# A change to a kernel

A Trainium2 kernel in raw Bass. Each change is traced through the code before it is run; then its result is given, and at the end why.

## The inputs

From the reference program:

~~~python
D_MODEL = 1024
BATCH = 1
SEQ = 256
DEPTH = 1
CHUNK = 64
SG_BLOCK = 128
A_WIDTH = 1024
A_GROUPS = 8
A_GROUP_DIM = A_WIDTH // A_GROUPS
B_WIDTH = 1024
B_GROUPS = 8
CONV_WIDTH = 3
D_FF = 4 * D_MODEL
N_BRANCHES = 2
EPS = 1e-6
IN_COLS = 2 * A_WIDTH + 3 * B_WIDTH + N_BRANCHES * D_MODEL
D_MIX = D_MODEL
D_MLSTM = D_MIX // 2
D_MOBA = D_MIX - D_MLSTM
MLSTM_HEADS = 4
MLSTM_HEAD_DIM = D_MLSTM // MLSTM_HEADS
MLSTM_CHUNK = 64
CONV_WIDTH_2 = 4
MOBA_HEADS = 8
MOBA_HEAD_DIM = D_MOBA // MOBA_HEADS
MOBA_BLOCK = 256
MOBA_TOPK = 3
MOBA_Q_CHUNK = 32
N_GROUPS = 4
EXPERTS_PER_GROUP = 8
N_EXPERTS = N_GROUPS * EXPERTS_PER_GROUP
EXPERT_TOPK = 2
D_EXPERT = 512
MOE_ROW_BLOCK = 256
IN_COLS_2 = 4 * D_MLSTM + 2 * MLSTM_HEADS + 3 * D_MOBA
_drawn_inputs = setup_inputs
def setup_inputs(seed=0):
    out = dict(first_inputs(seed))
    for name, value in second_inputs(seed + 1).items():
        if name != "x":
            out[name + "_2"] = value
    return out
def setup_inputs(seed=0):
    import zlib
    import numpy as np
    out = dict(_drawn_inputs(seed))
    spreads = {}
    factors = {'b_gate': 8.0,
     'b_ada_2': 2.906,
     'g_norm1_2': 8.0,
     'b_conv_2': 8.0,
     'g_mlstm_head_2': 8.0,
     'g_norm2_2': 5.031,
     'b_router_group_2': 8.0,
     'b_router_expert_2': 8.0,
     'g_final_2': 2.86}
    for name, (base, spread) in spreads.items():
        noise = np.random.default_rng([zlib.crc32(name.encode()), seed]).standard_normal(out[name].shape)
        drawn = base * np.exp(spread * noise) if base else spread * noise
        out[name] = __import__('jax').numpy.asarray(drawn.astype(out[name].dtype))
    for name, factor in factors.items():
        out[name] = (out[name] * factor).astype(out[name].dtype)
    return out
~~~

## The kernel

This version passes the check below. Parts that the changes do not touch are left out, as marked.

~~~python
import numpy as np
import concourse.bass as bass
from concourse import mybir
DT = mybir.dt
F32 = DT.float32
F32R = DT.float32r
I32 = DT.int32
ACT = mybir.ActivationFunctionType
ALU = mybir.AluOpType
AX = mybir.AxisListType.X
EPS = 1e-6
D = 1024
BIG = 1.0e30
FAR = 4096.0
NE = 32
# ... lines 16 to 56 left out
        self.raw, self.before = raw, before
# ... lines 58 to 64 left out
class Kit:
    def __init__(self, nc, A, out):
        self.A, self.out, self.nc = A, out, nc
        self.S = Sems(nc)
        self.bank = [nc.alloc_psum_tensor(f"bank{i}", [128, 512], F32) for i in range(8)]
        base = 16512
# ... lines 71 to 99 left out
        self.rs = small("rs", [128, 2, 16])
# ... lines 101 to 114 left out
        self.bgb = slot("bgb", 9, [128, 2048])
# ... lines 116 to 118 left out
        self.nfb = slot("nfb", 10, [128, 1024], F32, 4096)
# ... lines 120 to 175 left out
        self.GU = slot("GU", 1, [128, 512])
        self.SG = slot("SG", 1, [128, 4, SLOTS], F32, 2048)
        self.HT = slot("HT", 1, [128, 4, SLOTS], F32, 3072)
        self.YS = slot("YS", 1, [128, 512], F32, 4096)
        self.YH = slot("YH", 11, [128, 512], F32R)
        self.YL = slot("YL", 11, [128, 512], F32R, 6144)
        self.PP = [slot("PP0", 11, [128, 2, 4, SLOTS], F32R, 2048), slot("PP1", 1, [128, 2, 4, SLOTS], F32R, 6144)]
        self.PT = [slot(f"PT{k}", 10, [128, 256], F32R, 1024 * k) for k in range(4)]
        self.gfb = slot("gfb", 10, [128, 1024], F32, 4096)
        self.sqx = slot("sqx", 3, [128, 2, 1024])
        self.fin = slot("fin", 4, [128, 2, 1024])
# ... lines 187 to 189 left out
    def C(self, n, lo=0, hi=None, rows=slice(0, 128)):
        return self.cst[rows, CST[n] + lo:CST[n] + (CW[n] if hi is None else hi)]
    def V(self, n, k, rows=slice(0, 128)):
        return self.vec[rows, VEC[n] + k:VEC[n] + k + 1]
    def stat(self, k, n=1):
        return self.st[:, k:k + n]
    def order_weights(self):
        A, self.halves, self.of, n_ada = self.A, [], {"mm": [], "ada": []}, [0]
# ... lines 198 to 244 left out
        def expert(j, w, hf, src):
            self.half_of[j, w, hf] = len(self.experts)
            self.experts.append((src, j))
        def fixed(e, w, hf):
            expert(e, w, hf, A[("w_expert_gate_2", "w_expert_up_2", "w_expert_down_2")[w]][e, hf])
        def moving(j, w, hf):
            a = A[("w_expert_gate_2", "w_expert_up_2", "w_expert_down_2")[w]]
# ... lines 252 to 261 stand in the diff
                    one(j - 1, 2, 0)
                    one(j - 1, 2, 1)
            self.n_static = self.n_static or len(self.experts)
        self.mm = self.of["mm"]
    def expert_buffers(self, slot, base):
        S, n_mm = self.S, len(self.mm)
# ... lines 268 to 271 left out
        for r in (*range(RAW // 2, RAW), None, *range(RAW // 2)):
            if r is None:
# ... lines 274 to 284 left out
        buffer(slot("es8", 8, [128, 2048]), "es8", 0, ("route_mm", 1))
        buffer(slot("es0", 0, [128, 2048]), "es0", 0, ("kept", 1), ("tl", 2))
    def acc(self, g):
# ... lines 288 to 293 stand in the diff
        _, sem, before, _ = self.ebuf[i % len(self.ebuf)]
        return sem, before + 16 * (i // len(self.ebuf) + 1)
    def place_psum(self):
        S, self.at, self.before = self.S, {}, {}
        freed = [None] * 8
        def use(name, *places):
            self.at[name] = [self.bank[b] for b, _, _ in places]
            self.before[name] = [freed[b] for b, _, _ in places if freed[b] is not None]
            for b, sem, value in places:
                freed[b] = (S[sem], value)
# ... lines 304 to 407 left out
        for k in range(4):
            use(f"moe{k}", (4 + k, "fin", k + 1))
        def block_uses(base, n):
            p0 = base // 4
            for q in range(4):
# ... lines 413 to 424 stand in the diff
                    use("over", (2, "count", 1))
                if j < base + n:
                    use(f"turn{j}", (3, "pt", 4 * j + 4))
                if j > base:
                    use(f"hid{j - 1}", (2, "hf", j))
                if j < base + n and 4 * p < base + n:
                    use(f"gat{p}_{q}", ((j + 1) % 2, f"xt{q % 2}", 4 * p + q // 2 * 2 + 2))
# ... lines 432 to 437 stand in the diff
    def free(use):
        for sem, value in K.before[use]:
            e.wait_ge(sem, value)
    def turn(use, src, k):
# ... lines 442 to 465 left out
    def dense_half(n, xh, xl, hf, banks, start, stop, ready=None):
        s = n % RING
        for c in range(4):
            k = 4 * hf + c
# ... lines 470 to 484 left out
    def dense(use, n, xh, xl, ready=None, mid=None):
# ... lines 486 to 490 left out
    def dense_turned(use, n, xh, xl, ready=None, mid=None, each=None):
        free(use)
        b = K.at[use]
        for hf in range(2):
            s = (n + hf) % RING
            for c in range(4):
                k = 4 * hf + c
                part("hi", n + hf, c)
                if ready:
                    e.wait_ge(S["x_hi"], ready(k))
                for q in range(4):
# ... lines 502 to 504 left out
                    e.matmul(o, w_h, xh[:, k, :], start=k == 0 and q % 2 == 0, stop=False, skip_group_check=True)
                    if ready and q == 0:
                        e.wait_ge(S["x_lo"], ready(k))
                    e.matmul(o, w_h, xl[:, k, :], start=False, stop=False, skip_group_check=True)
                    if q == 0:
                        part("lo", n + hf, c)
                    m = e.matmul(o, w_l, xh[:, k, :], start=False, stop=k == 7, skip_group_check=True)
# ... lines 512 to 514 left out
            if hf == 0 and mid:
# ... lines 516 to 529 left out
    dense("V1", 2, K.hh, K.hl)
    dense("U0", 4, K.hh, K.hl)
    dense("U1", 6, K.hh, K.hl)
# ... lines 533 to 539 stand in the diff
            for g in range(4):
                o = 128 * (4 * q + g)
                m = e.matmul(b[:, 128 * g:128 * g + 128], K.ws[:, 4 * q + g, :], K.vt[:, t, o:o + 128], start=True,
# ... lines 543 to 549 left out
    def turn_a(q):
        e.wait_ge(S["a"], 16)
        for k in (2 * q, 2 * q + 1):
            turn(f"aT{k}", K.ut, k)
# ... lines 554 to 557 left out
    def turn_z(q):
        e.wait_ge(S["zt"], 4)
        for k in (2 * q, 2 * q + 1):
            turn(f"zT{k}", K.zt, k)
# ... lines 562 to 564 left out
    def turn_b():
        e.wait_ge(S["bt"], 4)
        for k in range(4):
            turn(f"bT{k}", K.bt, k)
# ... lines 569 to 575 left out
    def turn_m(q):
        e.wait_ge(S["m"], 2 * q + 2)
        for k in (2 * q, 2 * q + 1):
            turn(f"mT{k}", K.ga, k)
# ... lines 580 to 583 left out
    def turn_f(q):
        e.wait_ge(S["x"], X_AT["1"] + 2 * q + 2)
        for k in (2 * q, 2 * q + 1):
            turn(f"fT{k}", K.x, k)
    dense("wo0", 36, K.mh, K.ml, (lambda k: SPLIT["m"] + k // 2 + 1), last_m)
    dense("wo1", 38, K.mh, K.ml, mid=lambda: turn_f(0))
    def ff2_half(p, hf, n, ts, qs=(0, 1)):
# ... lines 591 to 593 left out
        for c in range(2):
            f = 2 * hf + c
            for t in ts:
                for which, lhs in ((0, K.zh), (1, K.zl)):
                    a = lhs[p % 2][:, f, 128 * t:128 * t + 128]
                    for q in qs:
                        o = b[2 * t + q][:, :]
                        r = slice(1024 * c + 512 * q, 1024 * c + 512 * q + 512)
# ... lines 602 to 652 left out
    def stay_busy(n, use, w=512):
        free(use)
        for _ in range(n):
            e.matmul(K.at[use][0][:, 0:w], C("ident"), K.cst[:, 0:w], start=True, stop=True)
# ... lines 657 to 805 left out
    def route(t, g):
# ... lines 807 to 813 left out
        for c in range(4 * g, 4 * g + 4):
            m = e.matmul(K.at["route"][0][:, 36 * t:36 * t + 36], K.h2T[:, c, 128 * t:128 * t + 128], K.wrs[:, c, :],
                         start=c == 0 and t == 0, stop=c == 7 and t == 1, skip_group_check=True)
        if t and g:
            m.then_inc(S["route_mm"], 1)
    def keep_x(t, q):
        free(f"moe{2 * t + q}")
        return e.matmul(K.at[f"moe{2 * t + q}"][0][:, :], C("ident"), K.x[:, t, 512 * q:512 * q + 512], start=True,
                        stop=False, skip_group_check=True)
# ... lines 823 to 833 left out
    stay_busy(1, "warm")
    turn_x(1, 1)
    stay_busy(1, "warm", 256)
# ... lines 837 to 841 left out
    stay_busy(3, "warm")
# ... lines 843 to 846 left out
    e.matmul(b[:, 0:64], C("lt"), MK.rearrange("p t n -> p (t n)"), start=True, stop=False, skip_group_check=True)
    e.matmul(b[:, 32:64], C("ones"), MK[:, 0, :], start=False, stop=True, skip_group_check=True).then_inc(S["route_mm"], 1)
    stay_busy(2, "warm")
    def blocks(base, n, weight):
        def gather(p, q):
# ... lines 852 to 854 left out
            for c in range(2):
                o = 128 * (2 * q + c)
                for i, (src, t) in enumerate(((K.th, 0), (K.th, 1), (K.tl, 0), (K.tl, 1))):
                    m = e.matmul(b[:, 256 * c:256 * c + 256].rearrange("p (x s) -> p x s", x=4), src[:, t, o:o + 128],
                                 K.PP[p % 2][:, t, :, :], start=i == 0, stop=i == 3, skip_group_check=True)
            m.then_inc(S["gat"], 1)
        def turn_p(j):
            k = j // 4 % 2
            free(f"turn{j}")
# ... lines 864 to 866 left out
            b = K.at[f"turn{j}"][0]
# ... lines 868 to 873 left out
        def gate_up(j, hf):
            b = K.at[f"gu{j}"][0]
            if hf == 0:
                free(f"gu{j}")
            halves = [K.half_of[j, w, hf] for w in range(2)]
            e.wait_ge(*K.loaded(halves[0]))
            e.wait_ge(*K.loaded(halves[1]))
            for c in range(4):
                k = 4 * hf + c
# ... lines 883 to 889 left out
        def middle(j):
            free(f"hid{j}")
            e.wait_ge(S["GU"], j + 1)
            for f in range(4):
                m = e.transpose(K.at[f"hid{j}"][0][:, 128 * f:128 * f + 128], K.GU[:, 128 * f:128 * f + 128],
                                C("ident"))
            m.then_inc(S["hid_mm"], 1)
        def down(j):
            free(f"down{j}")
            e.wait_ge(S["hf"], j + 1)
            b = K.at[f"down{j}"][0]
            for hf in range(2):
                i = K.half_of[j, 2, hf]
                e.wait_ge(*K.loaded(i))
                for c in range(2):
                    for q in range(2):
                        m = e.matmul(b[64 * q:64 * q + 64, :], K.HT[:, 2 * hf + c, :],
                                     K.weights(i)[:, 1024 * c + 512 * q:1024 * c + 512 * q + 512],
                                     start=hf == 0 and c == 0, stop=hf == 1 and c == 1)
# ... lines 909 to 921 stand in the diff
        for j in range(base, base + n - 1):
            gate_up(j, 0)
# ... lines 924 to 930 left out
            if j > base:
                middle(j - 1)
# ... lines 933 to 935 left out
                combine(j - 2)
            gate_up(j, 1)
# ... lines 938 to 951 stand in the diff
    blocks(0, NE, lambda t, j: K.tab[:, 0, t, j:j + 1])
    e.wait_ge(S["ovf"], 1)
    count = e.value_load(K.ovf[0:1, 0:1], min_val=0, max_val=NOV - 1)
    with e.If(count > 0):
        e.wait_ge(S["cn"], COUNTED + 89)
        blocks(NE, NOV, lambda t, j: K.ow[:, t, j:j + 1])
def act_program(e, K):
    S, raw, whi, bank, V, stat = K.S, K.raw, K.whi, K.bank, K.V, K.stat
    def hi(n):
# ... lines 961 to 964 left out
        e.activation(whi[n % RING][:, :], raw[h.raw][:, :], ACT.Copy).then_inc(S["hi"], 1)
    def hi_piece(n, c):
        h, o = K.mm[n], slice(512 * c, 512 * c + 512)
# ... lines 968 to 970 left out
        e.activation(whi[n % RING][:, o], raw[h.raw][:, o], ACT.Copy).then_inc(S["hi" if c == 3 else "hi_p"], 1)
    def two(b):
        return b[:, :].rearrange("p (c t) -> p c t", c=2)
    def squares(src, k, junk):
        e.activation(junk, src, ACT.Square, accum_out=stat(k)).then_inc(S["sq"], 1)
    def root(nth, k, w=2):
        e.wait_ge(S["ms"], nth)
        e.activation(stat(k, w), stat(k, w), ACT.Sqrt).then_inc(S["sd"], 1)
    def ada_cols_in(g):
        n = 4 if g < 4 else 16
        e.wait_ge(S["ada_c"], min(g, 4) + 1)
        e.activation(K.ada_cols[:, 4 * min(g, 4):4 * min(g, 4) + n], K.at[f"adac{g}"][0][:, 0:n],
                     ACT.Copy).then_inc(S["ada_cols"], 1)
    def ada_rows_in(g):
        if g < 10:
            k = g % 2
            e.wait_ge(S["ada_r"], ROWS[g])
            e.activation(K.gate1b[:, 512 * k:512 * k + 512], K.at[f"adar{g}"][0][:, :],
                         ACT.Copy).then_inc(S["ada_rows"], 1)
        else:
            e.wait_ge(S["ada_r"], 3)
            e.activation(K.gate2q[:, :], K.at["adar10"][0][:, :], ACT.Copy).then_inc(S["ada_rows"], 1)
    e.wait_ge(S["l_vec"], 16)
    e.activation(K.sc[:, :], K.vec[:, VEC["c"]:VEC["c"] + 8], ACT.Silu).then_inc(S["silu_c"], 1)
    for q in range(8):
# ... lines 996 to 998 left out
        e.activation(K.hh[:, q, :], K.at[f"xT{q % 4}"][0][:, 256 * (q // 4):256 * (q // 4) + 256], ACT.Copy,
                     scale=V("g_mix", q)).then_inc(S["x_hi"], 1)
# ... lines 1001 to 1009 left out
    root(1, 0)
    def leave(use, p, dst, o, fn, done, scaled=True):
        e.wait_ge(S["used"], 2 * p + 2)
        for t in range(2):
            d = dst[:, t, o:o + 512]
            if scaled:
                e.activation(d, K.at[use][t][:, :], fn, scale=stat(t)).then_inc(S[done], 1)
# ... lines 1017 to 1019 left out
    e.wait_ge(S["rs"], 1)
# ... lines 1021 to 1028 left out
    root(2, 8)
# ... lines 1030 to 1036 left out
    leave("cg0", 4, K.cgt, 0, ACT.Copy, "cgt")
# ... lines 1038 to 1040 left out
    leave("cg1", 5, K.cgt, 512, ACT.Copy, "cgt")
    hi(14)
    def a_hi(q):
        e.wait_ge(S["vn"], 2)
        for k in (2 * q, 2 * q + 1):
            e.wait_ge(S["turned"], TURNED["a"] + k + 1)
            e.activation(K.ah[:, 2 * k:2 * k + 2, :], two(K.at[f"aT{k}"][0]), ACT.Copy).then_inc(S["x_hi"], 1)
# ... lines 1048 to 1054 left out
    def conv(q):
        for k in (2 * q, 2 * q + 1):
            e.wait_ge(S["turned"], TURNED["z"] + k + 1)
            e.activation(K.zT[:, 2 * k:2 * k + 2, :], two(K.at[f"zT{k}"][0]), ACT.Copy).then_inc(S["zT"], 1)
        e.wait_ge(S["zT"], 2 * q + 2)
        e.wait_ge(S["zt"], 4)
        for c in range(4 * q, 4 * q + 4):
            e.activation(K.y[:, c, :], K.zT[:, c, :], ACT.Copy, scale=V("conv", 16 + c)).then_inc(S["conv0"], 1)
# ... lines 1063 to 1066 left out
    leave("bg0", 8, K.bt, 0, ACT.Copy, "bt")
    hi(21)
    leave("bg1", 9, K.bt, 512, ACT.Copy, "bt")
    hi(22)
    e.wait_ge(S["mixa"], 4)
    for k in range(4):
        e.wait_ge(S["cT"], k + 1)
        e.activation(K.ch[:, 2 * k:2 * k + 2, :], K.y[:, 2 * k:2 * k + 2, :], ACT.Copy).then_inc(S["x_hi"], 1)
# ... lines 1075 to 1100 left out
    def m_hi(q):
        e.wait_ge(S["used"], 28)
        for k in (2 * q, 2 * q + 1):
            e.wait_ge(S["turned"], TURNED["m"] + k + 1)
            e.activation(K.mh[:, 2 * k:2 * k + 2, :], two(K.at[f"mT{k}"][0]), ACT.Copy).then_inc(S["x_hi"], 1)
# ... lines 1106 to 1115 left out
    def f_hi(q):
        e.wait_ge(S["used"], 36)
        for k in (2 * q, 2 * q + 1):
            e.wait_ge(S["turned"], TURNED["f"] + k + 1)
            for c in range(2):
                e.activation(K.fh[:, 2 * k + c, :], K.at[f"fT{k}"][0][:, 256 * c:256 * c + 256], ACT.Copy,
                             scale=V("g_ff", 2 * k + c)).then_inc(S["x_hi"], 1)
    f_hi(0)
    hi(41)
    for t in range(2):
        e.wait_ge(S["x"], X_AT["1"] + t + 3)
        e.wait_ge(S["sq"], 5 + t)
# ... lines 1128 to 1132 left out
    for g in range(8):
# ... lines 1134 to 1141 left out
        for k in range(2):
            e.wait_ge(S["zsq"], 2 * g + k + 1)
            e.activation(K.zh[g % 2][:, 2 * k:2 * k + 2, :], K.zz[g % 2][:, 2 * k:2 * k + 2, :],
                         ACT.Copy).then_inc(S["zh"], 1)
# ... lines 1146 to 1149 left out
    for t in range(2):
        for n in range(2):
            i = 2 * t + n
            e.wait_ge(S["x"], X_AT["2"] + i + 1)
            e.wait_ge(S["sq"], 8 + 2 * i)
            squares(K.x[:, t, 512 * n:512 * n + 512], 24 + 4 * n + t, K.junk9[:, 512:1024])
            e.wait_ge(S["xg"], i + 1)
            e.wait_ge(S["sq"], 9 + 2 * i)
# ... lines 1158 to 1160 left out
    e.activation(K.Rb[:, :], K.at["Rb"][0][:, 0:256], ACT.Copy).then_inc(S["Rb"], 1)
# ... lines 1162 to 1167 left out
    root(5, 24)
# ... lines 1169 to 1172 left out
    e.wait_ge(S["rs"], 5)
    for t in range(2):
        e.activation(K.x[:, t, :], K.xg[:, t, :], ACT.Copy, scale=stat(24 + t)).then_inc(S["xn"], 1)
    hi(75)
    def leave_turned(use, n, dst, g, done):
        e.wait_ge(S["used"], n)
        for k in range(2):
            o = 4 * g + 2 * k
            e.activation(dst[:, o:o + 2, :], two(K.at[use][k]), ACT.Copy).then_inc(S[done], 1)
# ... lines 1182 to 1190 left out
    e.activation(R["w0"][:, :], R["w0"][:, :], ACT.Exp, scale=-1.0).then_inc(S["E"], 1)
# ... lines 1192 to 1194 left out
    def conv2(c0):
        e.wait_ge(S["gw_s"], 4)
        e.wait_ge(S["qT"], 2 if c0 == 0 else 4)
        for c in range(c0, c0 + 4):
            e.activation(K.qc[:, c, :], K.qT[:, c, :], ACT.Identity, scale=V("conv2", 24 + c),
# ... lines 1200 to 1205 left out
    for s_ in range(2):
        e.wait_ge(S["pen"], 2)
        d = K.ET[:, :, s_, 128 * s_:256]
        e.activation(d, d, ACT.Exp, scale=-1.0).then_inc(S["et_e"], 1)
# ... lines 1210 to 1214 left out
    leave("VA", 40, K.vat, 0, ACT.Copy, "vat", False)
# ... lines 1216 to 1220 left out
    for half in range(2):
        Sx = K.SX[half]
        e.wait_ge(S["mix_mm"], MIX["s"] + half + 1)
        for q in range(2):
            e.activation(Sx[:, 2 * q:2 * q + 2, 128:256],
                         K.at[f"att{half}"][1 + q][:, :].rearrange("p (h s) -> p h s", h=2)[:, :, 0:128],
                         ACT.Copy).then_inc(S["S_a"], 1)
    for half in range(2):
        Sx, k = K.SX[half], 72 + 28 * half
        e.wait_ge(S["mx"], 3 * half + 3)
        for hq in range(4):
            for t, o in ((0, slice(0, 128)), (1, slice(128, 384))):
                e.activation(Sx[:, hq, o], Sx[:, hq, o], ACT.Exp, bias=stat(k + 4 * t + hq), scale=ASC,
                             accum_out=stat(k + 8 + 4 * t + hq)).then_inc(S["exp"], 1)
    leave("VM", 41, K.vmt, 0, ACT.Copy, "vmt", False)
    hi(85)
    def probs_turned(half):
        for hq in (1, 3):
            e.wait_ge(S["pt_mm"], 4 * half + hq + 1)
            e.activation(K.PTt[half][:, hq, :], K.at[f"pt{half}{hq}"][0][:, 0:384], ACT.Copy).then_inc(S["pt_a"], 1)
# ... lines 1241 to 1246 left out
    def mix_hi(k, n):
        e.wait_ge(S["turned"], TURNED["mix"] + n)
        e.activation(K.mxh[:, 2 * k:2 * k + 2, :], two(K.at[f"mxT{k}"][0]), ACT.Copy).then_inc(S["x_hi"], 1)
    def head_hi(t):
        e.wait_ge(S["turned"], TURNED["mix"] + 3 + t)
        e.activation(K.mxh[:, 0:4, 128 * t:128 * t + 128],
                     K.at[f"mxT{t}"][0][:, :].rearrange("p (c s) -> p c s", c=4), ACT.Copy).then_inc(S["x_hi"], 1)
    mix_hi(2, 1)
    mix_hi(3, 2)
    for t in range(2):
        for h in range(4):
            i = 4 * t + h
            e.wait_ge(S["mnum"], i + 1)
            if i:
                e.wait_ge(S["sq"], 16 + i)
            squares(K.mix[:, t, 128 * h:128 * h + 128], 44 + 16 * t + h, K.junk1[:, :])
        root(6 + t, 44 + 16 * t, 4)
# ... lines 1264 to 1267 left out
    def x3_squares(t, g):
        e.wait_ge(S["x"], X_AT["3"] + 2 * t + g + 1)
        if t:
            e.wait_ge(S["sq"], 25 + g)
        e.activation(K.junk4[:, g, :], K.x[:, t, 512 * g:512 * g + 512], ACT.Square, scale=1.0 / 32,
                     accum_out=stat(4 * t + g)).then_inc(S["sq"], 1)
    def turned_x(t, g):
        e.wait_ge(S["turned"], TURNED["x3"] + 2 * t + g + 1)
        e.activation(K.h2T[:, 4 * g:4 * g + 4, 128 * t:128 * t + 128],
                     K.at[f"x3T{t}{g}"][0][:, :].rearrange("p (c s) -> p c s", c=4), ACT.Copy).then_inc(S["h2T_a"], 1)
    def normed(t):
        e.wait_ge(S["rs"], 8 + t)
        e.activation(K.th[:, t, :], K.x[:, t, :], ACT.Copy, scale=stat(4 * t)).then_inc(S["th"], 1)
    x3_squares(0, 0)
    x3_squares(0, 1)
    root(8, 0, 1)
# ... lines 1284 to 1289 left out
    root(9, 4, 1)
    normed(1)
    rs = K.rs
    e.wait_ge(S["rt"], 6)
    e.activation(rs[:, :, 8:12], rs[:, :, 8:12], ACT.Exp).then_inc(S["rx"], 1)
    e.wait_ge(S["rt"], 25)
    e.activation(rs[:, :, 8:9], rs[:, :, 8:9], ACT.Exp).then_inc(S["rx"], 1)
    def blocks(base, n):
        def turned_p(j):
            q, b = j % 4, K.at[f"turn{j}"][0]
# ... lines 1300 to 1306 stand in the diff
                e.activation(K.wsl[r, q:q + 1], b[0:64, 256:257], ACT.Copy).then_inc(S["pt"], 1)
        def gate_up(j):
            e.wait_ge(S["eused"], K.half_of[j, 1, 1] + 1)
            if j:
                e.wait_ge(S["hid_mm"], j)
            e.activation(K.GU[:, :], K.at[f"gu{j}"][0][:, :], ACT.Copy).then_inc(S["GU"], 1)
        def middle(j):
            e.wait_ge(S["hid_mm"], j + 1)
            if j:
                e.wait_ge(S["hf"], j)
            e.activation(K.SG[:, :, :], K.at[f"hid{j}"][0][:, :].rearrange("p (f g s) -> p f g s", f=4, g=2)[:, :, 0, :],
                         ACT.Silu).then_inc(S["silu"], 1)
        def down(j):
            e.wait_ge(S["ys"], j + 1)
            if j:
                e.wait_ge(S["comb"], j)
            e.activation(K.YH[:, :], K.YS[:, :], ACT.Copy).then_inc(S["yh"], 1)
        def gathered(p, q):
# ... lines 1325 to 1327 left out
            for c in range(2):
                k = 2 * q + c
                e.activation(K.XT[p % 2][:, k, :, :],
                             K.at[f"gat{p}_{q}"][0][:, 256 * c:256 * c + 256].rearrange("p (x s) -> p x s", x=4),
                             ACT.Identity, scale=K.a2c[:, k:k + 1],
                             bias=K.ada_cols[:, 16 + k:17 + k]).then_inc(S["xt1"], 1)
# ... lines 1334 to 1351 stand in the diff
                    gathered(j // 4 + 1, j % 4)
                gate_up(j)
        return count
    count = blocks(0, NE)
    with e.If(count > 0):
        blocks(NE, NOV)
        e.wait_ge(S["comb"], NE + NOV)
    e.wait_ge(S["warm"], 2)
    e.activation(stat(32), stat(33), ACT.Sqrt)
# ... lines 1361 to 1369 stand in the diff
    def ada_half():
        h = K.of["ada"][A_SUM[0]]
# ... lines 1372 to 1392 left out
    def lo_piece(n, c):
        h, o = K.mm[n], slice(512 * c, 512 * c + 512)
# ... lines 1395 to 1402 left out
    def inv_rms(nth, k, n, w=2):
        e.tensor_scalar(stat(k, w), stat(k, w), 1.0 / n, EPS, ALU.mult, ALU.add).then_inc(S["ms"], 1)
        e.wait_ge(S["sd"], nth)
        e.reciprocal(stat(k, w), stat(k, w)).then_inc(S["rs"], 1)
# ... lines 1407 to 1419 left out
    e.wait_ge(S["sq"], 2)
# ... lines 1421 to 1423 left out
    lo(5)
    lo(6)
# ... lines 1426 to 1432 stand in the diff
    lo(7)
    lo(8)
# ... lines 1435 to 1456 left out
    def z_out(g):
        e.wait_ge(S["used"], 14 + 2 * g)
        e.wait_ge(S["cgt"], 4)
        for t in range(2):
            o = slice(512 * g, 512 * g + 512)
# ... lines 1462 to 1486 left out
    for k in range(4):
        o = slice(2 * k, 2 * k + 2)
# ... lines 1489 to 1493 left out
    def gate_out(use, p, dst, g, which):
        e.wait_ge(S["used"], 2 * p + 2)
        for t in range(2):
# ... lines 1497 to 1503 stand in the diff
    gate_out("ga1", 11, K.ga, 1, 0)
    lo(26)
# ... lines 1506 to 1512 left out
    def branch_out(use, p, dst, g, sig, done):
        e.wait_ge(S["used"], 2 * p + 2)
        for t in range(2):
            o = slice(512 * g, 512 * g + 512)
# ... lines 1517 to 1540 left out
    def x1_out(g):
        e.wait_ge(S["used"], 38 + 2 * g)
        for t in range(2):
            o = slice(512 * g, 512 * g + 512)
# ... lines 1545 to 1560 left out
    e.wait_ge(S["sq"], 8)
# ... lines 1562 to 1564 left out
    e.wait_ge(S["rs"], 3)
# ... lines 1566 to 1568 left out
    for k in range(2):
        o, i_ = slice(32 * k, 32 * k + 4), slice(4 * k, 4 * k + 4)
# ... lines 1571 to 1574 left out
    for g in range(8):
# ... lines 1576 to 1579 left out
        for k in range(2):
            o = slice(2 * k, 2 * k + 2)
            e.wait_ge(S["relu"], 2 * g + k + 1)
            e.tensor_tensor(z_[:, o, :], z_[:, o, :], z_[:, o, :], ALU.mult).then_inc(S["zsq"], 1)
        for k in range(2):
            o = slice(2 * k, 2 * k + 2)
# ... lines 1586 to 1592 left out
    e.wait_ge(S["ada_cols"], 4)
    e.scalar_tensor_tensor(out=K.a1[:, :], in0=K.ada_cols[:, 8:16], scalar=1.0, in1=K.vec[:, VEC["g1"]:VEC["g1"] + 8],
                           op0=ALU.add, op1=ALU.mult).then_inc(S["a1"], 1)
# ... lines 1596 to 1602 stand in the diff
            o, i = slice(512 * n, 512 * n + 512), 2 * t + n
            if i < 3:
                e.wait_ge(S["ff2"], i + 1)
# ... lines 1606 to 1610 left out
            e.tensor_tensor(K.xg[:, t, o], K.x[:, t, o], K.nfb[:, o], ALU.mult).then_inc(S["xg"], 1)
    e.wait_ge(S["sq"], 16)
# ... lines 1613 to 1619 left out
    e.reciprocal(stat(28, 2), stat(28, 2)).then_inc(S["rs"], 1)
    e.wait_ge(S["rs"], 4)
# ... lines 1622 to 1644 left out
    e.reciprocal(stat(24, 2), stat(24, 2)).then_inc(S["rs"], 1)
# ... lines 1646 to 1651 left out
    e.tensor_scalar(R["i"][:, :], b[0:4, 0:256], V("bg", 0, slice(0, 4)), None, ALU.add).then_inc(S["gate"], 1)
    e.tensor_scalar(R["f"][:, :], b[32:36, 0:256], V("bg", 1, slice(32, 36)), None, ALU.add).then_inc(S["gate"], 1)
# ... lines 1654 to 1689 left out
    for h in range(4):
        e.wait_ge(S["dec_mm"], h + 2)
        for s_ in range(2):
            o = slice(128 * s_, 256)
# ... lines 1694 to 1696 left out
    for s_ in range(2):
        d = K.ET[:, :, s_, 128 * s_:128 * s_ + 128]
        e.tensor_tensor(d, d, C("pen_st").unsqueeze(1).broadcast_to([128, 4, 128]), ALU.add).then_inc(S["pen"], 1)
# ... lines 1700 to 1706 left out
    for half in range(2):
# ... lines 1708 to 1710 left out
        e.tensor_tensor(Sx[:, :, 0:128], b[0][:, :].rearrange("p (h s) -> p h s", h=4),
                        pen.broadcast_to([128, 4, 128]), ALU.add).then_inc(S["S_d"], 1)
        for q in range(2):
            e.wait_ge(S["S_a"], 2 * half + q + 1)
            e.tensor_tensor(Sx[:, 2 * q:2 * q + 2, 256:384],
                            b[1 + q][:, :].rearrange("p (h s) -> p h s", h=2)[:, :, 128:256],
                            pen.broadcast_to([128, 2, 128]), ALU.add).then_inc(S["S_d"], 1)
# ... lines 1718 to 1734 left out
    def probs_turned(half):
        for hq in (0, 2):
# ... lines 1737 to 1739 left out
            e.tensor_copy(K.PTt[half][:, hq, :], K.at[f"pt{half}{hq}"][0][:, 0:384]).then_inc(S["pt_d"], 1)
# ... lines 1741 to 1772 left out
    for t in range(2):
# ... lines 1774 to 1788 left out
        e.wait_ge(S["sq"], 20 + 4 * t)
        inv_rms(6 + t, k + 4, 128, 4)
        e.wait_ge(S["rs"], 6 + t)
# ... lines 1792 to 1815 left out
    def x3_rms(t):
        e.wait_ge(S["sq"], 26 + 2 * t)
# ... lines 1818 to 1820 left out
        e.reciprocal(stat(4 * t), stat(4 * t)).then_inc(S["rs"], 1)
    def normed_lo(t):
        e.wait_ge(S["rs"], 8 + t)
# ... lines 1824 to 1836 left out
    lg, rs = K.lg, K.rs
# ... lines 1838 to 1840 left out
    e.wait_ge(S["rs"], 9)
# ... lines 1842 to 1850 left out
    def wide(ap, n):
        return ap.broadcast_to([128, 2, n])
    def first_max(src, n, top, hot, tmp):
        io = C("iota32", 0, n).unsqueeze(1).broadcast_to([128, 2, n])
# ... lines 1855 to 1857 left out
        step(e.tensor_reduce(rs[:, :, 15:16], tmp, AX, ALU.min))
        step(e.tensor_tensor(hot, io, wide(rs[:, :, 15:16], n), ALU.is_equal))
    G, E_ = lg[:, :, 0:4], lg[:, :, 4:36]
    first_max(G, 4, rs[:, :, 0:1], rs[:, :, 4:8], rs[:, :, 8:12])
    step(e.tensor_tensor(rs[:, :, 8:12], G, wide(rs[:, :, 0:1], 4), ALU.subtract))
    step(e.tensor_scalar(rs[:, :, 4:8], rs[:, :, 4:8], BIG, -BIG, ALU.mult, ALU.add))
    step(e.tensor_tensor(T1.rearrange("p t (g n) -> p t g n", g=4), E_.rearrange("p t (g n) -> p t g n", g=4),
                         rs[:, :, 4:8].unsqueeze(3).broadcast_to([128, 2, 4, 8]), ALU.add))
    first_max(T1, 32, rs[:, :, 2:3], WT, T0)
    step(e.scalar_tensor_tensor(out=T1, in0=WT, scalar=-2 * BIG, in1=T1, op0=ALU.mult, op1=ALU.add))
    first_max(T1, 32, rs[:, :, 3:4], T2, T0)
# ... lines 1869 to 1873 left out
    def weigh(part):
        if part == 0:
            e.wait_ge(S["rx"], 1)
            step(e.tensor_reduce(rs[:, :, 1:2], rs[:, :, 8:12], AX, ALU.add))
            step(e.reciprocal(rs[:, :, 1:2], rs[:, :, 1:2]))
            step(e.tensor_tensor(rs[:, :, 8:9], rs[:, :, 3:4], rs[:, :, 2:3], ALU.subtract))
        else:
            e.wait_ge(S["rx"], 2)
            step(e.tensor_scalar(rs[:, :, 9:10], rs[:, :, 8:9], 1.0, None, ALU.add))
            step(e.reciprocal(rs[:, :, 9:10], rs[:, :, 9:10]))
            step(e.tensor_tensor(rs[:, :, 9:10], rs[:, :, 9:10], rs[:, :, 1:2], ALU.mult))
            step(e.tensor_tensor(rs[:, :, 8:9], rs[:, :, 8:9], rs[:, :, 9:10], ALU.mult))
            step(e.tensor_tensor(WT, WT, wide(rs[:, :, 9:10], 32), ALU.mult))
            step(e.tensor_tensor(T2, T2, wide(rs[:, :, 8:9], 32), ALU.mult))
# ... lines 1888 to 1896 left out
    def count_overflow(j):
# ... lines 1898 to 1916 left out
        elif j == 9 + NOV:
            counted(e.tensor_scalar(cnt[:, 7, 0:NOV], cnt[:, 6, 0:NOV], float(NE - 1), None, ALU.min))
            e.tensor_copy(K.ovf[:, 8:8 + NOV], cnt[:, 7, 0:NOV]).then_inc(S["ovf"], 1)
    io4 = C("iota64").unsqueeze(1).broadcast_to([128, 4, SLOTS])
    def blocks(base, n, rank):
        def one_hots(p):
            if p > 1:
                e.wait_ge(S["turnP"], 4 * p - 4)
            for t in range(2):
                src = rank[:, t, 4 * p - base:4 * p - base + 4].unsqueeze(2).broadcast_to([128, 4, SLOTS])
# ... lines 1927 to 1937 left out
        def middle(j):
            e.wait_ge(S["silu"], j + 1)
            if j:
                e.wait_ge(S["eused"], K.half_of[j - 1, 2, 1] + 1)
            e.tensor_tensor(K.HT[:, :, :], K.SG[:, :, :],
                            K.at[f"hid{j}"][0][:, :].rearrange("p (f g s) -> p f g s", f=4, g=2)[:, :, 1, :],
                            ALU.mult).then_inc(S["hf"], 1)
# ... lines 1945 to 1953 stand in the diff
            if base == 0:
                weigh(k)
            gathered(base // 4, 2 * k)
# ... lines 1957 to 1963 stand in the diff
                down(j - 2)
            if 2 <= j < NE:
                count_overflow(j)
            if base < j <= base + n:
                middle(j - 1)
# ... lines 1969 to 1973 left out
    count = blocks(0, NE, RK)
    with e.If(count > 0):
        assert n_cn[0] == COUNTED
        ok, ow = K.ok, K.ow
        kb = cnt[:, 4, :].unsqueeze(1).broadcast_to([128, 2, 32])
        hot = cnt[:, 5, :].unsqueeze(1).broadcast_to([128, 2, 32])
# ... lines 1980 to 1991 left out
            counted(e.tensor_reduce(ow[:, :, j:j + 1], T1, AX, ALU.add))
        blocks(NE, NOV, ok)
# ... lines 1994 to 2013 stand in the diff
        acc = K.acc(g)
        if g in (10, 11):
# ... lines 2016 to 2028 left out
    e.dma_start(K.ws[0:64, :, :], A["w_sT"][0:64]).then_inc(S["l_ws"], 16)
    e.dma_start(K.ws[64:128, :, 64:128], A["w_sT"][64:128, :, 64:128]).then_inc(S["l_ws"], 16)
# ... lines 2031 to 2039 stand in the diff
    e.dma_start(K.gw[:, :, :],
                A["w_in_2"][0][:, GT:GT + 8].rearrange("(c p) n -> p c n", p=128)).then_inc(S["l_gw"], 16)
# ... lines 2042 to 2047 left out
    e.dma_start(K.ghb[:, :], A["g_mlstm_head_2"].broadcast_to([128, 512])).then_inc(S["l_late"], 16)
    e.dma_start(K.wr[:, :, 0:4], A["w_router_group_2"][0].rearrange("(c p) n -> p c n", p=128)).then_inc(S["l_late"], 16)
    e.dma_start(K.wr[:, :, 4:36], A["w_router_expert_2"][0].rearrange("(c p) n -> p c n", p=128)).then_inc(S["l_late"], 16)
    e.dma_start(K.brb[:, 0:4], A["b_router_group_2"].broadcast_to([128, 4])).then_inc(S["l_late"], 16)
    e.dma_start(K.brb[:, 4:36], A["b_router_expert_2"].broadcast_to([128, 32])).then_inc(S["l_late"], 16)
    e.wait_ge(S["route_mm"], 1)
    e.dma_start(K.gfb[:, :], A["g_final_2"].broadcast_to([128, 1024])).then_inc(S["l_gfb"], 16)
def sp_program(e, K):
    S, A = K.S, K.A
# ... lines 2057 to 2093 left out
    with e.If(count > 0):
        for i in range(K.n_static, len(K.experts)):
            block = K.experts[i][1] - NE
# ... lines 2097 to 2107 stand in the diff
        block.sync(lambda e: sp_program(e, K))
        block.scalar(lambda e: act_program(e, K))
        block.gpsimd(lambda e: pool_program(e, K))
# ... lines 2111 to 2125 left out
_NAMES = ("x", "w_in", "b_gate", "norm_v_g", "w_proj_a", "w_proj_b", "w_out", "w_ff1", "w_ff2", "norm_final_g",
# ... lines 2127 to 2129 left out
def lay_out(inputs):
# ... lines 2131 to 2136 left out
    vecs = np.concatenate([by_part(i["norm_mix_g"]), by_part(i["norm_final_g"]), by_part(i["g_norm2_2"]), by_part(i["norm_ff_g"]), by_part(i["g_norm1_2"]),
# ... lines 2138 to 2140 left out
    for k in ("w_expert_gate_2", "w_expert_up_2", "w_expert_down_2"):
        a = i[k][0]
        a = a.reshape(NE, 2, a.shape[1] // 256, 128, a.shape[2]).transpose(0, 1, 3, 2, 4)
        arrays[k] = np.ascontiguousarray(a.reshape(NE, 2, 128, 2048))
    arrays["norm_final_g"] = arrays["norm_final_g"].reshape(1, -1)
# ... lines 2146 to 2151 left out
    A = {k: nc.dram_tensor(f"in_{k}", a.shape, F32, kind="ExternalInput").ap() for k, a in arrays.items()}
# ... lines 2153 to 2159 left out
    A, out = make(nc, arrays)
# ... lines 2161 to 2163 left out
~~~

## The check

Each version is built for the chip and then run in the instruction-level simulator with its race detector on. The run must end, and the outputs must be finite and agree with the reference within bounds. A version can fail by a data race, a semaphore race, a deadlock, NaN or inf, wrong values, a read of memory that it has not written, or a refusal by the build. The simulator fills memory that was never written with NaN and refuses most reads of bytes that still belong to an earlier tile. The race detector takes semaphore waits and drains, with what follows from them, as order. Queue order serves between TensorE's matmuls and transposes, except in the row-tile case below; on another engine it does not order a compute instruction's write after an earlier compute instruction's read, whatever the distance. It also counts as data races, when nothing orders them, two engines on one PSUM bank and 32-partition quadrant, reads included; two matmuls from different row tiles of one tiling mode into one bank and quadrant; and two Pool instructions in which different Q7 cores both read or both write the same 16 partitions, the cores being counted from each operand's start partition. A wait on an engine's compute instruction covers its earlier compute instructions. Most reads of SBUF or PSUM bytes last written under another tensor's name are refused, padding included.

## Change 1, to the kernel above

~~~diff
--- before.py
+++ after.py
@@ -252,10 +252,10 @@
             expert(NE + j, w, hf, lambda v: a[bass.ds(v, 1), hf].rearrange("a p n -> p (a n)"))
         for base, n, one in ((0, NE, fixed), (NE, NOV, moving)):
             for j in range(n + 1):
-                if j == n - 1:
-                    one(j - 1, 2, 0)
-                    one(j - 1, 2, 1)
                 for hf in range(2 if j < n else 0):
+                    if j == n - 1 and hf:
+                        one(j - 1, 2, 0)
+                        one(j - 1, 2, 1)
                     one(j, 0, hf)
                     one(j, 1, hf)
                 if j > 0 and j != n - 1:
@@ -288,6 +288,8 @@
         return self.ada_acc[g - 4 if 6 <= g < 10 else g % 2]
     def landed(self, h, c):
         return (self.S[f"first{c // 2}"], 16) if h.i == 0 else (self.S[f"raw{h.raw}"], h.loaded)
+    def parted(self, j):
+        return j if j < NE else j - 1
     def weights(self, i):
         return self.ebuf[i % len(self.ebuf)][0]
     def loaded(self, i):
@@ -413,12 +415,6 @@
                 use(f"gat{p0}_{q}", ((1, 2, 3, 1)[q], f"xt{q % 2}", 4 * p0 + q // 2 * 2 + 2))
             for j in range(base, base + n + 1):
                 p, q = j // 4 + 1, j % 4
-                if j == base + n - 1:
-                    use(f"hid{j - 1}", (2, "hf", j))
-                    use(f"down{j - 1}", (3, "ys", j))
-                    use(f"gu{j}", (j % 2, "GU", j + 1))
-                    use(f"turn{j}", (3, "pt", 4 * j + 4))
-                    continue
                 if j < base + n:
                     use(f"gu{j}", (j % 2, "GU", j + 1))
                 if j == 2:
@@ -432,6 +428,7 @@
                 if j > base:
                     use(f"down{j - 1}", (3, "ys", j))
         block_uses(0, NE)
+        use("busy", (0, "GU", NE - 1))
         block_uses(NE, NOV)
 def pe_program(e, K):
     S, raw, whi, wlo, bank, C = K.S, K.raw, K.whi, K.wlo, K.bank, K.C
@@ -533,7 +530,7 @@
     def mix_a(t):
         e.wait_ge(S["vn"], 2)
         e.wait_ge(S["ws_z"], 1)
-        e.wait_ge(S["l_ws"], 48)
+        e.wait_ge(S["l_ws"], 80)
         for q in range(2):
             free(f"mixa{t}{q}")
             b = K.at[f"mixa{t}{q}"][0]
@@ -909,13 +906,18 @@
                 m.then_inc(S["eused"], 1)
         def combine(j):
             e.wait_ge(S["pt"], 4 * j + 2)
-            e.wait_ge(S["yl"], j + 1)
+            whole = j == base + n - 1
+            if whole:
+                e.wait_ge(S["ys"], j + 1)
+            else:
+                e.wait_ge(S["yl"], K.parted(j) + 1)
             for t in range(2):
-                for y in (K.YH, K.YL):
+                for y in (K.YS,) if whole else (K.YH, K.YL):
                     for q in range(2):
                         r = slice(64 * q, 64 * q + 64)
-                        m = e.matmul(K.at[f"moe{2 * t + q}"][0][:, :], K.PT[j % 4][r, 128 * t:128 * t + 128], y[r, :],
-                                     start=False, stop=j == base + n - 1 and y is K.YL, skip_group_check=True)
+                        pt = K.PT[j % 4][r, 128 * t:128 * t + 128]
+                        m = e.matmul(K.at[f"moe{2 * t + q}"][0][:, :], pt.bitcast(F32) if whole else pt, y[r, :],
+                                     start=False, stop=whole, skip_group_check=True)
                 m.then_inc(S["comb" if t else "comb_t0"], 1)
         for q in range(4):
             gather(base // 4, q)
@@ -938,14 +940,16 @@
             if j > base:
                 down(j - 1)
         j = base + n - 1
-        middle(j - 1)
-        down(j - 1)
         gate_up(j, 0)
         turn_p(j)
+        middle(j - 1)
         combine(j - 2)
+        down(j - 1)
         gate_up(j, 1)
         combine(j - 1)
         middle(j)
+        if base == 0:
+            stay_busy(2, "busy")
         down(j)
         combine(j)
     e.wait_ge(S["tl"], 2)
@@ -1300,7 +1304,7 @@
             e.wait_ge(S["turnP"], j + 1)
             if j > 3:
                 e.wait_ge(S["comb"], j - 3)
-                e.wait_ge(S["yl"], j - 3)
+                e.wait_ge(S["ys"], j - 3)
             for r in (slice(0, 64), slice(64, 128)):
                 e.activation(K.PT[q][r, :], b[0:64, 0:256], ACT.Copy).then_inc(S["pt"], 1)
             for r in (slice(0, 64), slice(64, 128)):
@@ -1334,18 +1338,17 @@
         gathered(base // 4, 1)
         gathered(base // 4, 3)
         count = None
-        for j in range(base, base + n + 2):
-            if j == NE:
+        for j in range(base, base + n + 1):
+            if j == NE - 4:
                 e.wait_ge(S["ovf"], 1)
                 count = e.value_load(K.ovf[0:1, 0:1], min_val=0, max_val=NOV - 1)
-            if base + 1 < j != base + n:
+            if base + 1 < j < base + n:
                 down(j - 2)
-            if j < base + n - 1:
+            if j < base + n:
                 turned_p(j)
-            if base < j <= base + n:
+            if base < j:
                 middle(j - 1)
             if j == base + n - 1:
-                turned_p(j)
                 down(j - 1)
             if j < base + n:
                 if j % 2 and 4 * (j // 4 + 1) < base + n:
@@ -1361,9 +1364,16 @@
     for t in range(2):
         e.wait_ge(S["comb" if t else "comb_t0"], NE)
         for n in range(2):
+            if n:
+                e.wait_ge(S["fin"], 2 * t + 1)
             e.activation(K.sqx[:, t, 512 * n:512 * n + 512], K.at[f"moe{2 * t + n}"][0][:, :], ACT.Square,
                          scale=1.0 / 32, accum_out=stat(8 * t + n)).then_inc(S["sq"], 1)
-        root(10 + t, 8 * t, 1)
+        if t:
+            root(10, 0, 1)
+    root(11, 8, 1)
+    for t in range(2):
+        e.wait_ge(S["rs"], 10 + t)
+        e.activation(K.fin[:, t, 512:1024], K.fin[:, t, 512:1024], ACT.Copy, scale=stat(8 * t)).then_inc(S["out"], 1)
 def dve_program(e, K):
     S, raw, whi, wlo, bank, C, V, stat = K.S, K.raw, K.whi, K.wlo, K.bank, K.C, K.V, K.stat
     A_SUM = [0]
@@ -1426,7 +1436,7 @@
     e.wait_ge(S["sq"], 4)
     inv_rms(2, 8, D)
     e.wait_ge(S["rs"], 2)
-    e.wait_ge(S["l_ws"], 48)
+    e.wait_ge(S["l_ws"], 80)
     for t in range(2):
         e.scalar_tensor_tensor(out=K.vt[:, t, :], in0=K.vt[:, t, :], scalar=stat(8 + t), in1=K.gvb[:, :], op0=ALU.mult,
                                op1=ALU.mult).then_inc(S["vn"], 1)
@@ -1497,7 +1507,7 @@
             o, q = slice(512 * g, 512 * g + 512), slice(1024 * which + 512 * g, 1024 * which + 512 * g + 512)
             e.scalar_tensor_tensor(out=dst[:, t, o], in0=K.at[use][t][:, :], scalar=stat(t), in1=K.bgb[:, q],
                                    op0=ALU.mult, op1=ALU.add).then_inc(S["gr"], 1)
-    e.wait_ge(S["l_bgb"], 16)
+    e.wait_ge(S["l_ws"], 80)
     gate_out("ga0", 10, K.ga, 0, 0)
     lo(24)
     lo(25)
@@ -1596,7 +1606,7 @@
     e.wait_ge(S["a1"], 1)
     e.tensor_tensor(K.a1[:, :], K.a1[:, :], K.vec[:, VEC["g_nf"]:VEC["g_nf"] + 8], ALU.mult).then_inc(S["a1"], 1)
     e.wait_ge(S["st"], ST_AT["1"] + 2)
-    e.wait_ge(S["l_nfb"], 16)
+    e.wait_ge(S["l_ws"], 80)
     e.wait_ge(S["zl"], 16)
     for t in range(2):
         for n in range(2):
@@ -1945,9 +1955,13 @@
         def down(j):
             e.wait_ge(S["eused"], K.half_of[j, 2, 1] + 1)
             e.wait_ge(S["pt"], 4 * j + 4)
+            if j > base:
+                e.wait_ge(S["yl"], K.parted(j))
             e.scalar_tensor_tensor(out=K.YS[:, :], in0=K.at[f"down{j}"][0][:, :], scalar=K.wsl[:, j % 4:j % 4 + 1],
                                    in1=K.gate2q[:, :], op0=ALU.mult, op1=ALU.mult).then_inc(S["ys"], 1)
-            e.wait_ge(S["yh"], j + 1)
+            if j == base + n - 1:
+                return
+            e.wait_ge(S["yh"], K.parted(j) + 1)
             e.tensor_tensor(K.YL[:, :], K.YS[:, :], K.YH[:, :].bitcast(F32), ALU.subtract).then_inc(S["yl"], 1)
         one_hots(base // 4)
         for k in range(2):
@@ -1957,7 +1971,7 @@
         one_hots(base // 4 + 1)
         count = None
         for j in range(base, base + n + 2):
-            if j == NE:
+            if j == NE - 4:
                 e.wait_ge(S["ovf"], 2)
                 count = e.value_load(K.ovf[0:1, 0:1], min_val=0, max_val=NOV - 1)
             if base + 1 < j:
@@ -1994,20 +2008,32 @@
         e.wait_ge(S["comb"], NE + NOV)
     e.wait_ge(S["comb_t0"], NE)
     e.wait_ge(S["l_gfb"], 16)
-    for t in range(2):
+    def gained(t, n):
+        if n == 0:
+            e.wait_ge(S["sq"], 29 + 2 * t)
+        e.tensor_tensor(K.fin[:, t, 512 * n:512 * n + 512], K.at[f"moe{2 * t + n}"][0][:, :],
+                        K.gfb[:, 512 * n:512 * n + 512], ALU.mult).then_inc(S["fin"], 1)
+    def mean(t):
         k = 8 * t
-        if t:
-            e.wait_ge(S["comb"], NE)
         e.wait_ge(S["sq"], 30 + 2 * t)
         e.scalar_tensor_tensor(out=stat(k), in0=stat(k), scalar=EPS, in1=stat(k + 1), op0=ALU.add,
                                op1=ALU.add).then_inc(S["ms"], 1)
+    def scaled(t):
+        k = 8 * t
         e.wait_ge(S["sd"], 10 + t)
         e.reciprocal(stat(k), stat(k)).then_inc(S["rs"], 1)
         e.wait_ge(S["rs"], 10 + t)
-        for n in range(2):
-            o = slice(512 * n, 512 * n + 512)
-            e.scalar_tensor_tensor(out=K.fin[:, t, o], in0=K.at[f"moe{2 * t + n}"][0][:, :], scalar=stat(k),
-                                   in1=K.gfb[:, o], op0=ALU.mult, op1=ALU.mult).then_inc(S["fin"], 1)
+        e.wait_ge(S["fin"], 2 * t + 2)
+        e.tensor_scalar(K.fin[:, t, 0:512], K.fin[:, t, 0:512], stat(k), None, ALU.mult).then_inc(S["out"], 1)
+    gained(0, 1)
+    gained(0, 0)
+    mean(0)
+    e.wait_ge(S["comb"], NE)
+    gained(1, 1)
+    gained(1, 0)
+    mean(1)
+    scaled(0)
+    scaled(1)
 def pool_program(e, K):
     S, A = K.S, K.A
     def ada_start(g):
@@ -2031,9 +2057,9 @@
     e.wait_ge(S["raw2"], 16)
     e.dma_start(K.gvb[:, :], A["norm_v_g"].broadcast_to([128, 1024])).then_inc(S["l_ws"], 16)
     e.wait_ge(S["raw4"], 16)
-    e.dma_start(K.bgb[:, :], A["b_gate"].broadcast_to([128, 2048])).then_inc(S["l_bgb"], 16)
+    e.dma_start(K.bgb[:, :], A["b_gate"].broadcast_to([128, 2048])).then_inc(S["l_ws"], 16)
     e.wait_ge(S["raw5"], 16)
-    e.dma_start(K.nfb[:, :], A["norm_final_g"].broadcast_to([128, 1024])).then_inc(S["l_nfb"], 16)
+    e.dma_start(K.nfb[:, :], A["norm_final_g"].broadcast_to([128, 1024])).then_inc(S["l_ws"], 16)
     for g in range(7):
         ada_start(g)
     e.wait_ge(S["m"], 4)
@@ -2097,11 +2123,9 @@
             v = e.value_load(K.ovf[0:1, 8 + block:9 + block], min_val=0, max_val=NE - 1)
             load_expert(i, K.experts[i][0](v))
     for t in range(2):
-        for n in range(2):
-            o = slice(512 * n, 512 * n + 512)
-            e.wait_ge(S["fin"], 2 * t + n + 1)
-            e.dma_start(K.out[0, 128 * t:128 * t + 128, o], K.fin[:, t, o]).then_inc(S["s_out"], 16)
-    e.wait_ge(S["s_out"], 64)
+        e.wait_ge(S["out"], 2 * t + 2)
+        e.dma_start(K.out[0, 128 * t:128 * t + 128, :], K.fin[:, t, :]).then_inc(S["s_out"], 16)
+    e.wait_ge(S["s_out"], 32)
 def build_two_blocks(nc, A, out):
     K = Kit(nc, A, out)
     with nc.Block() as block:
~~~

### Trace

1. Hunks in order.
- Expert order: `one(j - 1, 2, *)` moves between the two halves of trip n-1.
- New `parted(j)`: j below NE, j-1 from NE.
- `block_uses`: special last trip removed (banks 1 to 3, names `hid`, `down`, `gu`, `turn`).
- `use("busy", (0, "GU", NE - 1))` on bank 0.
- `mix_a` and, later, three DVE waits move to `l_ws` 80; `l_bgb` and `l_nfb` go, on Pool too.
- PE `combine`: last block multiplies `YS` in F32; semaphores `ys`, `yl`.
- PE tail reordered, `stay_busy(2, "busy")` added.
- ACT `turned_p`: `yl` becomes `ys`. ACT loop: one trip fewer, `value_load` at NE-4.
- ACT and DVE ending: `sq`, `fin`, `ms`, `sd`, `rs`, new `out`; banks 4 to 7.
- DVE `down`: wait on `yl`, early return. DVE `value_load` at NE-4.
- SP: two output DMAs, each after `out`.

2. Expert order against PE order. Trip 31 lists (31,0,0), (31,1,0), (30,2,0), (30,2,1), (31,0,1), (31,1,1), and trip 32 lists (31,2,*). PE now runs `gate_up(31,0)`, `down(30)`, `gate_up(31,1)`, `down(31)`. These are the same order, so `eused` thresholds from `half_of` remain monotone. Closed.

3. PSUM uses. Trip 31 gives gu31 on bank 1, turn31 on bank 3, hid30 on bank 2, down30 on bank 3; trip 32 gives hid31 on 2, down31 on 3. No `gat` is placed, since 4*8 < 32 is false. down30 waits for `pt` 128, from `turned_p(31)`. That needs `turnP` 32, `comb` 28 and `ys` 28. PE issues `turn_p(31)` before `down(30)`, so no cycle. turn31 waits for down29, `ys` 30, which DVE gives in its trip 31 after PE's `down(29)`.

4. Does the tail deadlock? ACT trip 31: `down(29)`, `turned_p(31)`, `middle(30)` (`hid_mm` 31), `down(30)` (`ys` 31, `comb` 30), `gate_up(31)`. PE: `middle(30)` needs `GU` 31, given in ACT trip 30; `combine(29)` needs `yl` 30; `down(30)` needs `hf` 31; then `gate_up(31,1)`, `combine(30)` with `yl` 31, `middle(31)` with `GU` 32. DVE trip 32: `down(30)` gives `ys` 31, and waits `yh` 31 from ACT `down(30)`, whose `comb` 30 came from `combine(29)`. Each is produced before it is needed. ACT trip 32 does only `middle(31)`.

5. Bank 0 and `busy`. The last holder is gu30, freed at `GU` 31, so `free("busy")` waits for ACT's copy of gu30. ACT then reads gu31 in bank 1. No engine reads bank 0 until gu32, which PE overwrites itself. TensorE matmuls start and complete in program order. Closed.

6. Counts around the skipped block. `yl` and `yh` reach 31 after j=30 and skip j=31. For j=32, `parted` is 31, so `yh` and `yl` 32 are expected, and those are the next increments. For j=33 `down` waits `yl` 32. Correct. `ys` still increments for each block, so `turned_p` waiting for `ys` j-3 covers the read of `wsl` by block j-4.

7. `YS` as a PE operand. `combine(31)` waits for `ys` 32; `YS` is F32 in SBUF and `pt.bitcast(F32)` pairs it with F32. Bank 2t+q is always fed from rows 64q, so two row tiles never share a bank here. Can DVE overwrite `YS` in block 32 during that read? `down(32)` waits for `eused` of PE `down(32)`, which follows `combine(31)` on PE; that wait covers it. Within the blocks, the new `yl` wait covers `YL`'s read of `YS`, and `yh` behind it covers ACT's read.

8. `value_load` at trip 28. DVE waits for its own second `ovf` increment, in `count_overflow(9 + NOV)`. That lies before trip 28 if NOV is below 19; the value of NOV is left out. At most 512 routed rows over 64-slot blocks (`SLOTS` matches `iota64`) yield about 7 overflow blocks, so a small NOV is plausible. No fault is shown.

9. `l_ws`. Increments: `ws` twice, `gvb`, `bgb`, `nfb`, five times 16 = 80. Every printed wait is 80, so all five are required. Pool issues the last after `raw5` 16, an early weight load. No printed cycle, and no partial wait on mixed DMAs.

10. Ending, squares. The old waits give `sq` 28 beforehand. ACT squares moe0 (`sq` 29) while DVE `gained(0, 1)` reads moe1, a different bank. ACT's moe1 square waits for `fin` 1; DVE's moe0 read waits for `sq` 29. For t=1: `fin` 3 and `sq` 31. DVE waits for `comb` NE before touching banks 6 and 7. No bank is shared at once.

11. Ending, statistics. `mean(0)` makes `ms` 10, `mean(1)` makes 11. ACT runs `root(10)` after the t=1 squares, then `root(11)`. DVE mean(1) needs `sq` 32, which ACT gives before `root(10)`. `scaled(0)` waits for `sd` 10 and gives `rs` 10; `scaled(1)` waits for `sd` 11 and gives `rs` 11. No deadlock.

12. Ending, `out`. There are four increments on one semaphore: DVE `fin[:, 0, 0:512]` (D0), DVE `fin[:, 1, 0:512]` (D1), ACT `fin[:, 0, 512:1024]` (A0), ACT `fin[:, 1, 512:1024]` (A1). SP does `e.wait_ge(S["out"], 2 * t + 2)`; for t=0 the value 2 is meant to be D0 and A0. Can D0 and D1 alone meet it? D1 needs `sd` 11, `rs` 11 and `fin` 4. `sd` 11 is from `root(11, 8, 1)`, which precedes A0 on ACT. `rs` 11 and `fin` 4 are DVE's own. Nothing in `scaled(1)` waits for A0. So D0, D1 can both land with A0 still running, and SP passes.

13. The other pair: can A0 and A1 pass 2 without D0? A1 waits for `rs` 11, whose reciprocal comes after D0 on DVE, and a wait covers earlier instructions, so that pair is closed. D0 with D1 stays open. The consequence is that the t=0 DMA reads all 1024 columns of `K.fin[:, 0, :]`, while A0's in-place write of columns 512 to 1023 is unordered with it. The t=1 wait for 4 needs all four and is sound.

14. Ranking. Waits, banks and counts elsewhere close as printed. The fault is the SP wait for `out` 2, which different increments from two engines can meet. It does not depend on whether the actual timing makes A0 late, since the missing order is structural. The underlying DMA read of `fin` against A0 is the same hole seen as data, but the ambiguous wait is met first. Values would probably be right in the simulated timing. A semaphore race report is expected.

Verdict before the run: it fails with a semaphore race (chance of passing: 7 in 100).

### Result

The version failed with a semaphore race.

~~~text
SemaphoreRace: DVE (I-4902) increments semaphore 180:out from 3 to 4 and is not ordered after SP (I-1586)'s wait for it >= 2, which can be met by Activation (I-3020) (incremented it to 1) and also by this update: on hardware the wait may pass after either.
~~~

## Trying a fix

Step 12 found this: DVE I-4902, taking `out` from 3 to 4, is `scaled(1)`; SP I-1586 is the t=0 wait for 2; Activation I-3020 gave the first count. Each engine needs its own count. `fin`, already DVE's alone, can carry DVE's two, leaving `out` to ACT.

~~~diff
--- before.py
+++ after.py
@@ -2025,5 +2025,5 @@
         e.wait_ge(S["rs"], 10 + t)
         e.wait_ge(S["fin"], 2 * t + 2)
-        e.tensor_scalar(K.fin[:, t, 0:512], K.fin[:, t, 0:512], stat(k), None, ALU.mult).then_inc(S["out"], 1)
+        e.tensor_scalar(K.fin[:, t, 0:512], K.fin[:, t, 0:512], stat(k), None, ALU.mult).then_inc(S["fin"], 1)
     gained(0, 1)
     gained(0, 0)
@@ -2124,5 +2124,6 @@
             load_expert(i, K.experts[i][0](v))
     for t in range(2):
-        e.wait_ge(S["out"], 2 * t + 2)
+        e.wait_ge(S["fin"], t + 5)
+        e.wait_ge(S["out"], t + 1)
         e.dma_start(K.out[0, 128 * t:128 * t + 128, :], K.fin[:, t, :]).then_inc(S["s_out"], 16)
     e.wait_ge(S["s_out"], 32)
~~~

`gained` takes `fin` to 4, so `scaled(0)` makes 5 and `scaled(1)` 6, while ACT alone takes `out` to 1 and 2. SP's waits for 5 and 1, then 6 and 2, each count one engine's ordered updates and cover both halves. The earlier `fin` waits for 1 to 4 keep their meaning, and no semaphore is added. The remaining risk is a fault in the overflow branch or in the values, hidden until now; a pass is likely. Chance of passing: 86 in 100.

The patched version passed the check.

The pass confirms the split count: `fin` at 5 or 6 covers DVE's half and `out` at 1 or 2 covers ACT's, though the patched version was not run on a chip. It cures the fault and orders nothing beyond the two halves that each DMA reads. The split of the scaling and the joined DMAs stay. Neither hunk was tested alone. Separate counts are not the only way, although the try says that each engine needs its own: DVE's t = 1 increment ordered after ACT's t = 0 increment would also meet the rule, which was not run. The printed lines show no second place to mend.

## Why change 1 failed

For a wait for at least a count, an increment that it did not count, but that can also meet it in the place of a counted one, is safe only when ordered after the wait or after the increments that were counted; DVE's t = 1 increment was ordered after neither. Before the change SP waited on `fin`, raised by DVE alone in program order.

A chip can be harmed: the Trainium skill's architecture page says that engines run in parallel and synchronise only through semaphores, so the DMA could read columns 512 to 1023 of `K.fin[:, 0, :]` before they are scaled. That outcome was not run.

The trace in hindsight. The verdict was right. Step 12 decided it by pairing the two DVE increments against the wait for 2, and step 13 rightly closed the pair of the two ACT increments: `rs` 11 comes after DVE's t = 0 scaling.

Step 7 says "Bank 2t+q"; that is the index in the name `moe{2 * t + q}`, which `use(f"moe{k}", (4 + k, "fin", k + 1))` puts on bank 4 + 2t + q. Its point about row tiles holds.

Step 8 rested on a guess at the left-out NOV. Step 14's "Values would probably be right" was also a guess, and the failing version's values were not shown. The DMA against ACT's write, its second reading, is gone in the patched version, where SP waits for both writers. The pass also bears out, for the checker, the tail order and the `YS` matmul; the skipped `yl` count matters only in the overflow branch, and nothing printed shows whether the run took it.

To carry over. When work that feeds a counted wait is split over two engines with one semaphore, list every subset of increments that can reach the count. Check whether one engine can run ahead into the next round without the other.
